# A change to a kernel

A Trainium2 kernel in Tile. Each change is traced through the code before it is run; then its result is given, and at the end why.

## The inputs

From the reference program:

~~~python
D_MODEL = 1024
BATCH = 1
SEQ = 512
DEPTH = 2
N_MIXERS = 4
HEAD_DIM = 64
ROPE_THETA = 500000.0
ROT_DIM = HEAD_DIM // 4
Q_BLOCK = 128
A_HEADS = 16
A_KV_HEADS = 4
A_WINDOW = 128
B_HEADS = 16
B_Q_RANK = 384
B_KV_RANK = 256
B_NOPE = 64
B_ROPE = 32
B_V = 64
C_HEADS = 16
C_KV_HEADS = 4
C_CMP_LEN = 32
C_CMP_STRIDE = 16
C_CMP_HIDDEN = 128
C_SEL_LEN = 64
C_N_SEL = 16
C_WINDOW = 512
D_HEADS = 8
D_SUB = 64
M_GROUPS = 4
M_PER_GROUP = 8
M_EXPERTS = M_GROUPS * M_PER_GROUP
M_TOPK = 2
M_HIDDEN = 512
LN_EPS = 1e-5
RMS_EPS = 1e-6
CTX_LEN = 256
GRID_W = 64
EPS = 1e-6
NEG_INF = -1e30
GLA_HEADS = 6
GLA_DK = 32
GLA_DV = 64
GLA_LOWRANK = 16
GLA_TAU = 16.0
GLA_CHUNK = 16
ROPE_BASE = 10000.0
SC_WIDTH = 256
SC_GROUPS = 4
NA_HEADS = 6
NA_DH = 64
NA_WIN_ROWS = 8
NA_WIN_COLS = 16
FFN_DIM = 2816
GLA_QK = GLA_HEADS * GLA_DK
GLA_V = GLA_HEADS * GLA_DV
NA_W = NA_HEADS * NA_DH
MIX_WIDTH = GLA_V + SC_WIDTH + NA_W
_drawn_inputs = setup_inputs
def setup_inputs(seed=0):
    out = dict(first_inputs(seed))
    for name, value in second_inputs(seed + 1).items():
        if name != "x":
            out[name + "_2"] = value
    return out
def setup_inputs(seed=0):
    import zlib
    import numpy as np
    out = dict(_drawn_inputs(seed))
    spreads = {}
    factors = {'a_sinks': 6.532,
     'b_q_norm': 8.0,
     'b_kv_norm': 7.293,
     'gla_wg2_fw_2': 2.717,
     'gla_bg_fw_2': 8.0,
     'gla_wg2_bw_2': 2.858,
     'gla_bg_bw_2': 8.0,
     'gla_norm_g_2': 6.408,
     'sc_conv_b_2': 8.0,
     'na_rpb_2': 64.0,
     'ffn_conv_b_2': 7.059,
     'norm_ffn_g_2': 2.954}
    for name, (base, spread) in spreads.items():
        noise = np.random.default_rng([zlib.crc32(name.encode()), seed]).standard_normal(out[name].shape)
        drawn = base * np.exp(spread * noise) if base else spread * noise
        out[name] = jnp.asarray(drawn.astype(out[name].dtype))
    for name, factor in factors.items():
        out[name] = (out[name] * factor).astype(out[name].dtype)
    return out
~~~

## The kernel

This version passes the check below. Parts that the changes do not touch are left out, as marked.

~~~python
import copy
from contextlib import ExitStack, contextmanager, nullcontext
import numpy as np
import concourse.bass as bass
import concourse.tile as tile
import concourse.bacc as bacc
from concourse import mybir
from concourse.bass_utils import run_bass_kernel_spmd
F32 = mybir.dt.float32
F32R = mybir.dt.float32r
BF16 = mybir.dt.bfloat16
I32 = mybir.dt.int32
# ... lines 13 to 16 left out
PSUM = bass.MemoryType.PSUM
NEG = -1e30
def shape_constants():
    p = np.arange(128)
    c = {}
    c["ident"] = np.eye(128)
    i, j = p[:, None], np.arange(256)[None, :]
    dist = 128 + i - j
    c["maskA"] = np.where((dist >= 0) & (dist < 128), 0.0, NEG)
    c["maskB"] = np.concatenate([np.zeros((128, 384)), np.where(p[None, :] <= p[:, None], 0.0, NEG)], 1)
    c["before"] = p[:, None] < p[None, :]
    c["ones"] = np.ones((128, 128))
    c["slot64"] = np.tile(np.arange(64), (128, 1))
# ... lines 30 to 35 stand in the diff
        ang = (np.arange(512, dtype=np.float32)[:, None] * inv[None, :]).astype(np.float64)
        cc = np.concatenate([np.cos(ang), np.cos(ang)], 1)
        ss = np.concatenate([-np.sin(ang), np.sin(ang)], 1)
        pk = lambda a: a.reshape(4, 128, rot).transpose(1, 0, 2).reshape(128, 4 * rot)
        return pk(cc), pk(ss)
    c["cosA"], c["sinA"] = rope(8, 16)
    c["cosB"], c["sinB"] = rope(16, 32)
    inv = (10000.0 ** (-np.arange(8) / 8)).astype(np.float32)
    t = np.arange(512)
    f = lambda a: (a.astype(np.float32)[:, None] * inv[None, :]).astype(np.float64)
    ang = np.concatenate([f(t // 64), f(t % 64)], 1)
    pk = lambda a: a.reshape(4, 128, -1).transpose(1, 0, 2).reshape(128, -1)
    c["cosC"], c["sinC"] = pk(np.repeat(np.cos(ang), 2, 1)), pk(np.sin(ang))
    same = (p[:, None] // 32) == (p[None, :] // 32)
    j, i = p[:, None], p[None, :]
    late, li = j % 32 >= 16, i % 32 >= 16
    c["Lf"] = np.where(same & li & late & (j <= i), 1, np.where(same & ~li & ~late & (j > i), -1, 0)) / 16.0
    c["Lb"] = np.where(same & ~li & ~late & (j >= i), 1, np.where(same & li & late & (j < i), -1, 0)) / 16.0
    c["half16"] = ((p[:, None] // 16) == np.arange(8)[None, :]) / 16.0
    c["chunk"] = (p[:, None] // 32) == np.arange(4)[None, :]
    c["half2"] = ((p[:, None] // 64) == np.arange(2)[None, :]) / 64.0
    e = np.zeros((128, 3, 128))
    for q in range(6):
        e[q, q // 2, 64 * (q % 2):64 * (q % 2) + 64] = 1
    c["spread6"] = e.reshape(128, 384)
    c["flip"] = p[:, None] + p[None, :] == 127
    col, cc = p[:, None] // 8, np.arange(31)[None, :]
    for nm, b, lo in (("na0", 0, 0), ("na1", 1, 8), ("na3", 3, 33)):
        q = 16 * b + col
# ... lines 65 to 71 stand in the diff
    p = np.arange(128)
    same = (p[:, None] // 32) == (p[None, :] // 32)
    f = np.where(same & (p[:, None] <= p[None, :]), -1, 0)
    b = np.where(same & (p[:, None] >= p[None, :]), -1, 0)
    return np.concatenate([f, f, b, b], 1).astype(np.int32)
CONSTS = shape_constants()
CONST_AT = {}
CONST_N = [0] * 5
for _k, _v in CONSTS.items():
    _g = 0 if _k == "ident" else 2 if _k in SECOND else 3 if _k in MOE else 4 if _k in MLA else 1
    CONST_AT[_k] = (_g, CONST_N[_g], _v.shape[1])
    CONST_N[_g] += _v.shape[1]
def packed_constants(g):
    return np.ascontiguousarray(np.concatenate([v for k, v in CONSTS.items() if CONST_AT[k][0] == g], 1))
def bcast_rows(ap, n, parts=128):
    return bass.AP(tensor=ap.tensor, offset=ap.offset, ap=[[0, parts], [1, n]])
class Net:
    def __init__(self, nc, tc, ins, ctx):
# ... lines 90 to 93 left out
        self.ident = self.c("ident")
        self.hp = self.pool(ctx, "hp", 1)
        self.wp = self.pool(ctx, "wp", 3)
        self.dp = self.pool(ctx, "dp", 1, space=bass.MemoryType.DRAM)
    def beside(self):
        b = copy.copy(self)
# ... lines 100 to 102 left out
    def pool(self, es, name, bufs, **kw):
        return es.enter_context(self.tc.tile_pool(name=name, bufs=bufs, side=self.side, reuse_waits="tile", **kw))
    def new_x(self):
        x = self.hp.tile([128, 4, 1024], F32, name="x", tag="x")
        return [x[:, t] for t in range(4)]
    def bank(self, tag, shape=(128, 512)):
        tag, bufs = self.banks.get(tag, (tag, 2))
        return self.pp.tile(list(shape), F32, name=tag, tag=tag, bufs=bufs)
    def load_consts(self, pool, g):
        self.cst[g] = pool.tile([128, CONST_N[g]], F32, name=f"cst{g}")
        self.dma(self.cst[g], self.ins[f"consts{g}"])
        if g == 2:
            self.andm = pool.tile([128, 4, 128], I32, name="andm")
            self.dma(self.andm, self.ins["masks"].rearrange("p (d i) -> p d i", d=4))
    def c(self, name):
        g, o, n = CONST_AT[name]
        return self.cst[g][:, o:o + n]
# ... lines 120 to 122 left out
    def granule(self, shape):
        return self.wp.tile(shape, F32, name="w", tag="w")
    def load_w(self, src, size=1024):
        nc = self.nc
        _, kc, n = src.shape
        step = max(1, min(kc, size // n))
        his, los = [], []
        for k0 in range(0, kc, step):
            k1 = min(kc, k0 + step)
            raw = self.granule([128, step, n])
# ... lines 133 to 137 left out
    def split_granule(self, raw, n):
        hi, lo = (self.whp.tile(list(raw.shape), F32R, name=f"w{a}", tag=f"w{a}") for a in "hl")
# ... lines 140 to 146 left out
    def stage(self, whp=0):
        with ExitStack() as es:
# ... lines 149 to 152 left out
            self.lp = self.pool(es, "lp", 2)
            yield
    def split(self, hi, lo, src):
        self.nc.scalar.copy(hi, src)
# ... lines 157 to 159 left out
        mm(ps, ah, bh, start=start, stop=False)
        mm(ps, ah, bl, start=False, stop=False)
        mm(ps, al, bh, start=False, stop=stop)
    def transpose_in(self, tiles, T):
# ... lines 164 to 166 left out
        for t, x in enumerate(tiles):
            for g in range(2):
                tp = self.bank("tp", [128, 4, 128])
                for k in range(4):
                    nc.tensor.transpose(tp[:, k], x[:, (4 * g + k) * 128:(4 * g + k + 1) * 128], self.ident)
# ... lines 172 to 174 left out
    def dense_tok(self, aT, w, tiles, kc, n, tag="mm"):
# ... lines 176 to 181 left out
    def rstd(self, var, eps, n=1):
        V = self.nc.vector
        p = var.shape[0]
        sm = lambda nm: self.sp.tile([128, n], F32, name=nm, tag=f"{nm}{n}", bufs=4)[:p]
        ve, y, b = sm("rs_v"), sm("rs_y"), sm("rs_b")
        V.tensor_scalar(ve, var, eps, None, op0=ALU.add)
        V.tensor_scalar(y.bitcast(I32), ve.bitcast(I32), -0.5, 1597463007.0, op0=ALU.mult, op1=ALU.add)
# ... lines 189 to 194 left out
    def ln_params(self, i, k):
        nc = self.nc
        gb = [self.granule([128, 1024]) for _ in range(2)]
# ... lines 198 to 200 left out
    def layer_norm(self, out, r, gb):
        nc = self.nc
        st = self.sp.tile([128, 2, 6], F32, name="ln_st")
        mv = self.sp.tile([128, 2], F32, name="ln_mv")
        for a in range(2):
            nc.vector.bn_stats(st[:, a], r[:, 512 * a:512 * a + 512])
        nc.vector.bn_aggr(mv, st)
        y = self.rstd(mv[:, 1:2], 1e-5)
        nb = self.sp.tile([128, 1], F32, name="ln_nb")
        nc.vector.scalar_tensor_tensor(nb, mv[:, 0:1], -1.0, y, op0=ALU.mult, op1=ALU.mult)
        nc.scalar.activation(out, r, AF.Identity, scale=y, bias=nb)
        nc.vector.tensor_tensor(out, out, gb[0], op=ALU.mult)
        nc.vector.tensor_tensor(out, out, gb[1], op=ALU.add)
    def rope_half(self, out, src, cos, sin, nh, rot, off):
# ... lines 215 to 218 left out
        bc = lambda a: a[:, None, :].to_broadcast([128, nh, a.shape[1]])
# ... lines 220 to 223 left out
    def swa(self, xt):
        with ExitStack() as es:
            self.psum(es, po=1)
            oT = self.pool(es, "oT", 1).tile([128, 8, 512], F32, name="oT")
            with self.stage(whp=5):
                self.load_consts(self.php, 1)
                self._swa(xt, oT)
            with self.stage(whp=8):
                return self.out_proj(oT, self.ins["a_w_o"][0], 0, lambda t: xt[t], lambda: xt)
    def _swa(self, xt, oT):
        nc, ins = self.nc, self.ins
        xT = self.transpose_in(xt, 512)
        w_in = ins["a_w_in"][0]
        wsl = lambda c0: w_in[:, c0:c0 + 512].rearrange("(k p) n -> p k n", p=128)
        sinks = self.sp.tile([128, 16], F32, name="sinks", bufs=1)
# ... lines 239 to 243 left out
        for t, ps in self.dense_tok(xT, w, range(4), 8, 512):
            kd = self.sp.tile([128, 4, 2, 64], F32, name="kd")
            pk = ps[:, :256].rearrange("p (h d) -> p h d", d=64)
            nc.scalar.copy(kd[:, :, 0, 16:], pk[:, :, 16:])
            self.rope_half(kd[:, :, 0], pk, tab("cosA", t, 16), tab("sinA", t, 16), 4, 16, 0)
            nc.scalar.copy(v[:, t], ps[:, 256:])
            nc.vector.tensor_copy(kd[:, :, 1], kd[:, :, 0])
            tp = self.bank("tp", [128, 4, 128])
            for h in range(4):
                nc.tensor.transpose(tp[:, h], kd[:, h].rearrange("p a d -> p (a d)"), self.ident)
            nc.scalar.copy(kT[:, :, t * 128:t * 128 + 128], tp)
        def q_slice(s):
            w = self.load_w(wsl(512 * s))
            qT = self.lp.tile([128, 4, 512], F32, name="qT")
            for t, ps in self.dense_tok(xT, w, range(4), 8, 512):
                q = self.sp.tile([128, 8, 64], F32, name="q")
                pq = ps.rearrange("p (h d) -> p h d", d=64)
                nc.scalar.copy(q[:, :, 16:], pq[:, :, 16:])
                self.rope_half(q, pq, tab("cosA", t, 16), tab("sinA", t, 16), 8, 16, 0)
                tp = self.bank("tp", [128, 4, 128])
                for h in range(4):
                    nc.tensor.transpose(tp[:, h], q[:, 2 * h:2 * h + 2].rearrange("p a d -> p (a d)"), self.ident)
                nc.scalar.copy(qT[:, :, t * 128:t * 128 + 128], tp)
            return qT
        def attend(s, qT, t):
            for hk in range(2):
# ... lines 270 to 273 left out
                pm = self.lp.tile([128, 4, 256], F32, name="pm")
# ... lines 275 to 313 left out
    def pv(self, pm, nh, nk, v_of, out):
# ... lines 315 to 317 left out
        for c in range(ncn):
            tp = self.bank("tp", [128, 4, 128])
            for g in range(nh):
                nc.tensor.transpose(tp[:, g], pm[:, g, 128 * c:128 * c + 128], self.ident)
            pT = self.lp.tile([128, 4, 128], F32, name="pT", bufs=2)
            (nc.scalar.copy if c % 2 else nc.vector.tensor_copy)(pT[:, :nh], tp[:, :nh])
            for g in range(nh):
                q = 64 * (g % 2)
                nc.tensor.matmul(po[q:q + 64, g // 2], v_of(g, c), pT[:, g], start=c == 0 and g < 2, stop=c == ncn - 1,
                                 skip_group_check=True)
        nc.scalar.copy(out, po)
    def out_proj(self, oT, w_o, i, x_in, x_out):
        nc = self.nc
        ws = [self.w_cols(w_o, c, 512) for c in (0, 512)]
        lnp = self.ln_params(i, 0)
        parts = self.token_parts(oT)
        xs = x_out()
        for t, x in enumerate(xs):
            src = x_in(t)
            for s, w in enumerate(ws):
                ps = self.bank("mm")
                for k in range(8):
                    self.mm3(ps, parts[t][0][:, k], parts[t][1][:, k], w[0][k], w[1][k], k == 0, k == 7)
# ... lines 341 to 346 stand in the diff
        for t in range(aT.shape[2] // 128):
            parts.append([self.lp.tile([128, 8, 128], F32R, name=f"c{a}", bufs=aT.shape[2] // 128) for a in "hl"])
            self.split(*parts[t], aT[:, :, 128 * t:128 * t + 128])
        return parts
    def reload(self, t):
        x = self.lp.tile([128, 1024], F32, name="xin", bufs=4)
        self.nc.sync.dma_start(x, self.xd[128 * t:128 * t + 128])
        return x
    def mla(self, xt):
        with ExitStack() as es:
            self.psum(es, sc=1, po=1)
            with ExitStack() as e2:
# ... lines 359 to 362 left out
                with self.stage(whp=4):
                    self.mla_down(xt, cT, kr)
# ... lines 365 to 367 left out
            with self.stage(whp=8):
                return self.out_proj(oT, self.ins["b_w_o"][0], 1, self.reload, self.new_x)
    def mla_down(self, xt, cT, kr):
        nc, ins = self.nc, self.ins
        xT = self.transpose_in(xt, 512)
        w_d = ins["b_w_down"][0]
        col = lambda nm, n: ins[nm][0].rearrange("(k p) -> p k", p=128)
        gains = self.sp.tile([128, 5], F32, name="gains", bufs=1)
# ... lines 376 to 379 left out
        for c0, n, k0, kn in ((0, 384, 0, 3), (384, 288, 3, 2)):
            w = self.load_w(w_d[:, c0:c0 + n].rearrange("(k p) n -> p k n", p=128))
            d = 128 * kn
            for t, ps in self.dense_tok(xT, w, range(4), 8, n):
                ss = self.sp.tile([128, 1], F32, name="ss")
                cn = self.lp.tile([128, 384], F32, name="cn")
# ... lines 386 to 393 left out
                for k in range(kn):
                    nc.tensor.transpose(tp[:, k], cn[:, 128 * k:128 * k + 128], self.ident)
# ... lines 396 to 401 left out
    def mla_heads(self, cT, kr, oT):
# ... lines 403 to 407 left out
        def heads_T(src, dst, t):
            tp = self.bank("tp", [128, 4, 128])
            for h in range(4):
                nc.tensor.transpose(tp[:96, h], src[:, h], self.ident)
            for a in range(2):
                nc.scalar.copy(dst[a][:, :, t * 128:t * 128 + 128], tp[:96, 2 * a:2 * a + 2])
        def project(s):
            qT = [self.lp.tile([96, 2, 512], F32, name="qTB", bufs=4) for _ in range(2)]
            kT = [self.lp.tile([96, 2, 512], F32, name="kTB", bufs=4) for _ in range(2)]
            v = self.lp.tile([128, 4, 256], F32, name="vB")
            w = self.load_w(w_ukv[:, 512 * s:512 * s + 512].rearrange("(k p) n -> p k n", p=128))
            for t, ps in self.dense_tok(ckv, w, range(4), 2, 512):
# ... lines 420 to 422 left out
                nc.vector.tensor_copy(kk[:, :, 64:], kr[:, t:t + 1].to_broadcast([128, 4, 32]))
                nc.scalar.copy(v[:, t].rearrange("p (h d) -> p h d", d=64), pk[:, :, 64:])
                heads_T(kk, kT, t)
            w = self.load_w(w_uq[:, 384 * s:384 * s + 384].rearrange("(k p) n -> p k n", p=128))
            for t, ps in self.dense_tok(cq, w, range(4), 3, 384):
                pq = ps.rearrange("p (h d) -> p h d", d=96)
                q = self.sp.tile([128, 4, 96], F32, name="qB")
                nc.scalar.copy(q[:, :, :64], pq[:, :, :64])
# ... lines 431 to 433 left out
        def attend(s, qT, kT, v):
            for a in range(2):
                for t in range(4):
                    nk = 128 * t + 128
                    mask = self.c("maskB")[:, 512 - nk:]
                    pm = self.lp.tile([128, 2, 512], F32, name="pmB")
# ... lines 440 to 448 left out
                            oT[:, 2 * s + a:2 * s + a + 1, t * 128:t * 128 + 128])
        qk = [project(0)]
        for s in range(4):
            if s < 3:
                qk.append(project(s + 1))
            attend(s, *qk[s])
    def moe(self, i, xt, y_rows, meanwhile):
# ... lines 456 to 462 stand in the diff
        V = nc.vector
        wr = self.lp.tile([128, 8, 36], F32, name="wr", bufs=1)
        with nc.allow_non_contiguous_dma(reason="router weights"):
            nc.sync.dma_start(wr[:, :, :4], ins["moe_w_group"][i].rearrange("(k p) n -> p k n", p=128))
            nc.sync.dma_start(wr[:, :, 4:], ins["moe_w_expert"][i].rearrange("(k p) n -> p k n", p=128))
        lg = sm([128, 4, 36], "lg")
        for t in range(4):
            xT = self.lp.tile([128, 8, 128], F32, name="xTr", tag="xg")
            for g in range(2):
                tp = self.bank("tp", [128, 4, 128])
                for k in range(4):
                    nc.tensor.transpose(tp[:, k], xt[t][:, (4 * g + k) * 128:(4 * g + k + 1) * 128], self.ident)
                (V.tensor_copy if g else nc.scalar.copy)(xT[:, 4 * g:4 * g + 4], tp)
# ... lines 476 to 479 left out
        bc = lambda a, n: a[:, :, None].to_broadcast([128, 4, n])
        row = lambda nm, n: self.c(nm)[:, None, :].to_broadcast([128, 4, n])
        def first_max(src, n, iota, out, mx):
            V.tensor_reduce(mx, src, axis=AX.X, op=ALU.max)
            key = sm([128, 4, n], f"key{n}")
            V.tensor_tensor(key, src, bc(mx, n), op=ALU.is_equal)
            V.scalar_tensor_tensor(key, key, -64.0, row(iota, n), op0=ALU.mult, op1=ALU.add)
            kmin = sm([128, 4], "kmin")
            V.tensor_reduce(kmin, key, axis=AX.X, op=ALU.min)
            V.tensor_tensor(out, key, bc(kmin, n), op=ALU.is_equal)
        gm, og, eg, gs = sm([128, 4], "gm"), sm([128, 4, 4], "og"), sm([128, 4, 4], "eg"), sm([128, 4], "gs")
        first_max(lg[:, :, :4], 4, "group4", og, gm)
        V.tensor_tensor(eg, lg[:, :, :4], bc(gm, 4), op=ALU.subtract)
        nc.scalar.activation(eg, eg, AF.Exp)
        V.tensor_reduce(gs, eg, axis=AX.X, op=ALU.add)
        el = sm([128, 4, 32], "el")
        V.tensor_scalar(og, og, 1.0, -NEG, op0=ALU.subtract, op1=ALU.mult)
        V.tensor_tensor(el.rearrange("p t (g e) -> p t g e", g=4), lg[:, :, 4:].rearrange("p t (g e) -> p t g e", g=4),
                        og[:, :, :, None].to_broadcast([128, 4, 4, 8]), op=ALU.add)
        M1, M2, v1, v2 = sm([128, 4, 32], "M1"), sm([128, 4, 32], "M2"), sm([128, 4], "v1"), sm([128, 4], "v2")
        first_max(el, 32, "expert32", M1, v1)
        V.scalar_tensor_tensor(el, M1, 3 * NEG, el, op0=ALU.mult, op1=ALU.add)
        first_max(el, 32, "expert32", M2, v2)
        W1, W2 = self.php.tile([128, 4], F32, name="W1"), self.php.tile([128, 4], F32, name="W2")
        V.tensor_tensor(v2, v2, v1, op=ALU.subtract)
        nc.scalar.activation(v2, v2, AF.Exp)
        V.scalar_tensor_tensor(v1, v2, 1.0, gs, op0=ALU.add, op1=ALU.mult)
        V.reciprocal(W1, v1)
        V.tensor_tensor(W2, W1, v2, op=ALU.mult)
        M = sm([128, 4, 32], "M")
        V.tensor_tensor(M, M1, M2, op=ALU.add)
        pr = self.bank("mm", [128, 5, 32])
        first = True
        for t in range(5):
            for u in range(min(t + 1, 4)):
                lhs = self.c("before") if u == t else self.c("ones")
                nc.tensor.matmul(pr[:, t], lhs, M[:, u], start=first, stop=t == 4 and u == 3, skip_group_check=True)
                first = False
# ... lines 518 to 521 left out
        V.tensor_scalar(ov, n_e, 64.0, None, op0=ALU.is_gt)
# ... lines 523 to 530 left out
        nov = sm([128, 1], "nov", I32)
        V.tensor_copy(nov, oe[:, 31:32])
        ob = sm([128, 32], "obx")
        V.tensor_tensor(ob, oe, ov, op=ALU.subtract)
        lt, R, tmp = sm([128, 4, 32], "lt"), sm([128, 4, 32], "R"), sm([128, 4, 32], "tmp")
        far = sm([128, 32], "far")
        bce = lambda a: a[:, None, :].to_broadcast([128, 4, 32])
        V.tensor_scalar(lt, rank, 64.0, None, op0=ALU.is_ge)
        V.tensor_scalar(far, ob, 64.0, 1984.0, op0=ALU.mult, op1=ALU.add)
        V.scalar_tensor_tensor(far, self.c("expert32"), -64.0, far, op0=ALU.mult, op1=ALU.add)
        V.tensor_tensor(R, lt, bce(far), op=ALU.mult)
        V.tensor_tensor(R, R, rank, op=ALU.add)
        V.scalar_tensor_tensor(R, row("expert32", 32), 64.0, R, op0=ALU.mult, op1=ALU.add)
        idx = []
        for nm, m in (("idx1", M1), ("idx2", M2)):
            V.tensor_tensor(tmp, R, m, op=ALU.mult)
            f = sm([128, 4], nm + "f")
            V.tensor_reduce(f, tmp, axis=AX.X, op=ALU.add)
            ix = self.php.tile([128, 4], I32, name=nm)
            V.tensor_copy(ix, f)
            idx.append(ix)
# ... lines 552 to 569 stand in the diff
            for k in range(8):
                for r, w in ((slice(0, 64), wg), (slice(64, 128), wu)):
                    nc.tensor.matmul(ps[r], xg[:, k], w[k], start=k == 0, stop=k == 7)
            hid = self.lp.tile([128, 512], F32, name="hid")
            nc.scalar.activation(hid[64:], ps[:64], AF.Silu)
            V.tensor_tensor(hid[64:], hid[64:], ps[64:], op=ALU.mult)
            tp = self.bank("tp", [128, 4, 64])
            for k in range(4):
                nc.tensor.transpose(tp[:, k], hid[64:, k::4], self.ident[64:, 64:])
            hT = self.lp.tile([128, 4, 64], F32, name="hT")
            V.tensor_copy(hT, tp)
            py = self.bank("mm")
            for k in range(4):
                for h in range(2):
                    nc.tensor.matmul(py[64 * h:64 * h + 64], hT[:, k], wd[k][:, 512 * h:512 * h + 512], start=k == 0,
                                     stop=k == 3)
            nc.scalar.copy(y, py)
        def stream(shape):
            self.nstream += 1
            if self.nstream % 14 < 3:
                return self.granule(shape)
# ... lines 591 to 598 stand in the diff
                for src, kk in ((w_g, 8), (w_u, 8), (w_d, 4)):
                    parts = []
                    for h in range(4):
                        w = stream([128, kk // 4, 4096 // kk])
                        nc.sync.dma_start(w, src[e].rearrange("(p k) f -> p k f", k=kk)[:, h * kk // 4:(h + 1) * kk // 4])
                        parts += [w[:, k] for k in range(kk // 4)]
                    ws.append(parts)
                y = self.lp.tile([128, 512], F32, name="y")
                expert(xg[:, :, 64 * j:64 * j + 64], *ws, y)
                for h in range(2):
                    nc.gpsimd.dma_start(y_rows[64 * e:64 * e + 64, 512 * h:512 * h + 512], y[64 * h:64 * h + 64])
        meanwhile()
# ... lines 611 to 613 left out
        with tc.For_i(0, n_over, 1):
            V.tensor_scalar(tau, tau, 1.0, None, op0=ALU.add)
            ind, tmp1, eid, obe = sm([128, 32], "ind"), sm([128, 32], "tmp1"), sm([128, 1], "eid"), sm([128, 1], "obe")
            V.tensor_scalar(ind, ob, tau, None, op0=ALU.is_le)
            V.scalar_tensor_tensor(ind, oe, tau, ind, op0=ALU.is_gt, op1=ALU.mult)
            V.scalar_tensor_tensor(tmp1, ind, 1.0, self.c("expert32"), op0=ALU.mult, op1=ALU.mult, accum_out=eid)
            V.scalar_tensor_tensor(tmp1, ind, 1.0, ob, op0=ALU.mult, op1=ALU.mult, accum_out=obe)
            rko = sm([128, 4, 1], "rko")
            for t in range(4):
                V.scalar_tensor_tensor(tmp1, ind, 1.0, rkm[:, t], op0=ALU.mult, op1=ALU.mult, accum_out=rko[:, t])
# ... lines 624 to 630 stand in the diff
                view = src.rearrange("l e (p h k) f -> (l e p h) (k f)", h=4, k=kk // 4)
                for h in range(4):
                    V.scalar_tensor_tensor(fi, eid, 128.0, self.c("part"), op0=ALU.mult, op1=ALU.add)
                    V.tensor_scalar(fi, fi, 4.0, float(4 * 32 * 128 * i + h), op0=ALU.mult, op1=ALU.add)
                    wi = self.sp.tile([128, 1], I32, name="wi")
                    V.tensor_copy(wi, fi)
                    w = stream([128, 1024])
                    nc.gpsimd.indirect_dma_start(out=w, out_offset=None, in_=view,
                                                 in_offset=bass.IndirectOffsetOnAxis(ap=wi[:, :1], axis=0))
                    w = w.rearrange("p (k f) -> p k f", k=kk // 4)
                    parts += [w[:, k] for k in range(kk // 4)]
                ws.append(parts)
            y = self.lp.tile([128, 512], F32, name="y")
            expert(xg[:, :, :64], *ws, y)
            V.scalar_tensor_tensor(fi, tau, 128.0, self.c("half_row"), op0=ALU.mult, op1=ALU.add)
            V.tensor_scalar(fi, fi, 4096.0, None, op0=ALU.add)
            yi = self.sp.tile([128, 1], I32, name="yi")
            V.tensor_copy(yi, fi)
            nc.gpsimd.indirect_dma_start(out=y_rows.rearrange("r (h c) -> (r h) c", h=2),
# ... lines 650 to 656 stand in the diff
                nc.gpsimd.indirect_dma_start(out=y, out_offset=None, in_=y_rows,
                                             in_offset=bass.IndirectOffsetOnAxis(ap=idx[k][:, t:t + 1], axis=0))
# ... lines 659 to 668 stand in the diff
        with ExitStack() as es:
            self.psum(es)
            wp = self.pool(es, "adw", 4)
            lp = self.pool(es, "adp", 1)
            cc = lp.tile([128, 8, 2], F32, name="cc")
            for r, nm in enumerate(("c_2", "c_ctx_2")):
                src = ins[nm] if nm == "c_ctx_2" else ins[nm][0]
                with nc.allow_non_contiguous_dma(reason="two small vectors"):
                    nc.sync.dma_start(cc[:, :, r], src.rearrange("(p k) -> p k", k=8))
            sT = lp.tile([128, 8, 32], F32, name="sT")
            nc.vector.memset(sT, 0.0)
            nc.scalar.activation(sT[:, :, :2], cc, AF.Silu)
            for l in range(2):
                w = ins["w_ada_2"][l].rearrange("(p k) n -> p k n", k=8)
                for b in range(3):
# ... lines 684 to 694 left out
                    row = lp.tile([128, 512], F32, name="row")
                    cols = [slice(c, c + 512) for c in range(2048 * b, 2048 * b + 2048, 512)]
                    for q, c in enumerate(cols):
                        self.dma(row[32 * q:32 * q + 32], bcast_rows(ins["b_ada_2"][l, c], 512, 32))
                    nc.vector.tensor_tensor(row, ps, row, op=ALU.add)
                    for q, c in enumerate(cols):
# ... lines 701 to 703 left out
    def columns(self, l):
        nc, ins = self.nc, self.ins
        with ExitStack() as es:
# ... lines 707 to 709 left out
            rows = lambda ap: ap.rearrange("(a p) -> a p", p=128)
            nc.vector.memset(pr, 0.0)
            cw, sw = ins["ffn_conv_w_2"][l], ins["sc_conv_w_2"][l]
            for nm, src in (("mix", ins["norm_mix_g_2"][l]), ("ffn", ins["norm_ffn_g_2"][l]), ("cw0", cw[0]), ("cw1", cw[1]),
# ... lines 714 to 716 left out
                self.dma(pr[a:a + src.shape[0] // 128, q], rows(src))
# ... lines 718 to 721 left out
            for st in range(2):
                m = rows(self.mod[l, st])
# ... lines 724 to 726 left out
            for q in range(2):
                nc.tensor.transpose(ps[:, q], pr[:, q], self.ident)
            nc.tensor.transpose(ps[:, 2, :64], mr, self.ident[:64, :64])
# ... lines 730 to 747 left out
    def modulated(self, pool, xs, st, which):
        nc = self.nc
        T = 128 * len(xs)
        xh = pool.tile([128, 8, T], F32R, name="xTh", tag="xTh")
        xl = pool.tile([128, 8, T], F32R, name="xTl", tag="xTl")
        for t, x in enumerate(xs):
            y = self.token_rstd(x)
            for g in range(2):
# ... lines 756 to 758 left out
                for k in range(4):
                    nc.tensor.transpose(tp[:, k], xn[:, 128 * k:128 * k + 128], self.ident)
# ... lines 761 to 770 left out
    def t2k(self, shape):
        return self.lp.tile(shape, F32, name="t2k", tag="t2k", bufs=4 if self.side == "left" else 3)
# ... lines 773 to 785 left out
        ps = self.bank("mm")[:n, :T]
# ... lines 787 to 794 left out
    def mixer(self, l, st, xs=None, src=None, dst=None):
# ... lines 796 to 800 left out
        with ExitStack() as es:
# ... lines 802 to 806 left out
            with ExitStack() as e2:
                self.g6 = self.pool(e2, "g6", 8 if lat else 6)
                self.gp = self.pool(e2, "gp", 2)
                self.ends = self.gp.tile([128, 1728 if lat else 192], F32, name="ends", bufs=1)
# ... lines 811 to 815 left out
                with ExitStack() as e3:
                    xp = self.pool(e3, "xTp", 1)
                    self.lp = self.pool(e3, "lp", 2)
                    if lat:
                        xT = self.modulated(xp, xs, st, 0)
# ... lines 821 to 830 left out
                with ExitStack() as e3:
                    self.lp = self.pool(e3, "lp", 2)
# ... lines 833 to 838 left out
                if not lat:
                    for o, a in ((0, self.sfin), (192, self.kcT), (960, self.cv)):
                        n = a.shape[1] * a.shape[2]
                        self.dma(self.ctx_out[l][:, o:o + n].rearrange("p (a b) -> p a b", a=a.shape[1]), a)
            if last:
                return
            with ExitStack() as e2:
                if lat:
                    self.whp = self.pool(e2, "whp", 8)
                    self.lp = self.pool(e2, "lp", 2)
                    return self.add_gated(self.reload, self.new_x, ins["w_out_2"][l], l, st)
                xs = self.rows_in(e2, src)
                self.wp = self.pool(e2, "bw", 2)
                self.whp = self.pool(e2, "whp", 2)
                self.lp = self.pool(e2, "lp", 1)
                self.add_gated(lambda t: xs[t], lambda: xs, ins["w_out_2"][l], l, st)
                self.rows_out(dst, xs)
    def rows_in(self, es, src):
        xp = self.pool(es, "xp", 1)
        xs = [xp.tile([128, 1024], F32, name=f"xc{t}") for t in range(src.shape[0] // 128)]
        for t, x in enumerate(xs):
            self.dma(x, src[128 * t:128 * t + 128])
        return xs
    def rows_out(self, dst, xs):
        for t, x in enumerate(xs):
            self.dma(dst[128 * t:128 * t + 128], x)
    def add_gated(self, x_in, x_out, w_src, l, st):
        nc = self.nc
        g = self.lp.tile([128, 1024], F32, name="grow", bufs=1)
# ... lines 868 to 874 left out
        xs, src = x_out(), [x_in(t) for t in range(len(parts))]
        todo = [(t, c) for t in range(len(parts)) for c in range(0, 1024, n)]
        for t, c in todo if lat else sorted(todo, key=lambda a: a[1]):
# ... lines 878 to 884 left out
            nc.vector.tensor_tensor(xs[t][:, c:c + n], src[t][:, c:c + n], y, op=ALU.add)
        return xs
    def in_heads(self, l, w_in, xT, T, lat, last):
        nc, V = self.nc, self.nc.vector
        nt = T // 128
        g6 = lambda nm, shape, dt=F32: self.g6.tile(shape, dt, name=nm, tag="g6")
# ... lines 891 to 920 left out
        for t, ps in self.dense_tok(xT, w, range(nt), 8, 384):
# ... lines 922 to 932 left out
        for t, ps in self.dense_tok(xT, w, range(nt), 8, 416):
# ... lines 934 to 940 left out
        nc, V = self.nc, self.nc.vector
# ... lines 942 to 961 left out
        for j, ps in chunks(O["nav"], 384):
# ... lines 963 to 968 left out
        for j, ps in chunks(O["nak"], 384):
# ... lines 970 to 973 left out
        for j, ps in chunks(O["naq"], 384):
            nc.scalar.activation(grid(self.nqT[:, j]), psg(ps), AF.Copy, scale=0.125)
        self.rT = g6("rT", [128, 3, T])
        for j, ps in chunks(O["r"], 384):
            nc.scalar.activation(self.rT[:, j], ps, AF.Silu)
        hold = {}
        for c, ps in chunks(O["b"], 768):
# ... lines 981 to 1002 left out
    def pv_head(self, pm, vs, po, par):
        nc = self.nc
        for a in range(0, len(vs), 4):
            part = vs[a:a + 4]
# ... lines 1007 to 1013 left out
    def na(self, l):
        nc, V = self.nc, self.nc.vector
        pad = self.rpb_padded(l)
        for b in range(4):
# ... lines 1018 to 1027 left out
            for j in range(3):
                po = self.bank("po", [128, 128])
                for par in range(2):
                    h = 2 * j + par
                    rows = slice(64 * par, 64 * par + 64)
# ... lines 1033 to 1065 left out
    def ctx_attention(self, T):
        nc, V = self.nc, self.nc.vector
        for t in range(T // 128):
            for j in range(3):
                po = self.bank("po", [128, 128])
                for par in range(2):
                    h = 2 * j + par
                    rows = slice(64 * par, 64 * par + 64)
# ... lines 1074 to 1087 left out
        nc, V = self.nc, self.nc.vector
# ... lines 1089 to 1093 left out
        V.scalar_tensor_tensor(self.z, self.z, 0.0, e, op0=ALU.min, op1=ALU.subtract)
    def gla(self, l, T, lat, last):
        nc, V = self.nc, self.nc.vector
        nt, nch = T // 128, T // 32
        g6 = lambda nm, shape: self.g6.tile(shape, F32, name=nm, tag="g6")
        one = lambda nm, shape: self.sp.tile(shape, F32, name=nm, tag=f"{nm}{nt}", bufs=1)
# ... lines 1100 to 1104 left out
        two = lambda a: a[:, None, :].to_broadcast([128, 2, 192])
        d2 = lambda a: a.rearrange("p (d f) -> p d f", d=2)
        for t in range(nt):
            q, k = qk[:, t, :192], qk[:, t, 192:]
            pb = self.bank("sc")
            for d, nm in enumerate(("Lf", "Lb")):
# ... lines 1111 to 1125 left out
            for src, dst, cp in ((qd, qdT, nc.scalar.copy), (ki[:, t], kiT, V.tensor_copy)):
                tp = self.bank("tp", [128, 4, 128])
                for b in range(3):
                    nc.tensor.transpose(tp[:, b], src[:, 128 * b:128 * b + 128], self.ident)
# ... lines 1130 to 1136 left out
        X = self.gp.tile([128, 3, nch, 64], F32, name="X", bufs=1)
        state = lambda j: X[:, :, j] if j >= 0 else self.sfin if lat else None
        for t in range(nt):
            vm = []
            for c in (0, 2):
                vm.append(g6("vm", [128, 2, 384]))
                for n in range(2):
                    V.tensor_scalar(vm[-1][:, n], vv[:, t], self.c("chunk")[:, c + n:c + n + 1], None, op0=ALU.mult)
            for d in range(2):
# ... lines 1146 to 1153 left out
                for rows, b in ((slice(0, 128), 2 * d), (half, 1)):
                    dst = X[rows, b, j:j + 4]
                    nc.scalar.copy(dst if d == 0 else dst[:, ::-1], pu[rows, b - d])
# ... lines 1157 to 1167 left out
        for rows, b, o in ((slice(0, 128), 0, 0), (slice(0, 64), 1, 0), (slice(64, 128), 1, 1), (slice(0, 128), 2, 1)):
            nc.gpsimd.tensor_copy(dn[rows, b], se[rows, b, o:o + nch])
        for t in range(nt):
            def scores(g):
                rows = slice(32 * g, 32 * g + 32)
                pa = self.bank("sc", [128, 4, 128])
                for b in range(3):
                    nc.tensor.matmul(pa[:, b], kiT[rows, t, b], qdT[rows, t, b], start=True, stop=True)
                am = self.gp.tile([128, 3, 128], F32, name="am")
                V.tensor_tensor(am.bitcast(I32), pa[:, :3].bitcast(I32), self.andm[:, g // 2:g // 2 + 3], op=ALU.bitwise_and)
# ... lines 1178 to 1180 left out
            def intra(po, g, am):
                for b in range(3):
                    h = (4 * b + g) % 6
                    nc.tensor.matmul(out(po, 4 * b + g), vv[:, t, 64 * h:64 * h + 64], am[:, b], start=b == 0, stop=False,
                                     skip_group_check=True)
            def inter(po, g):
                for n in range(4):
                    for a in range(g, 12, 4):
                        j = 4 * t + n if a < 6 else nch - 1 - 4 * t - n
                        if state(j - 1) is not None:
                            cols = slice(32 * n, 32 * n + 32)
                            rows = slice(32 * g, 32 * g + 32)
                            nc.tensor.matmul(out(po, a)[:, cols], state(j - 1)[rows, a // 4], qdT[rows, t, a // 4, cols],
                                             start=False, stop=False, skip_group_check=True)
# ... lines 1195 to 1200 left out
            V.tensor_tensor(q4, q4, dn[:, :, 4 * t:4 * t + 4, None].to_broadcast([128, 3, 4, 32]), op=ALU.mult)
            for g in (0, 1):
                inter(po, g)
            nc.scalar.copy(oT, po)
# ... lines 1205 to 1210 left out
    def gla_norm(self, T):
        nc, V = self.nc, self.nc.vector
# ... lines 1213 to 1216 left out
        ss = self.sp.tile([128, 4, 6], F32, name="gss", bufs=1)
# ... lines 1218 to 1225 left out
        for t in range(nt):
            ps = self.bank("tp")
            nc.tensor.transpose(ps[:6, :128], y[:, 6 * t:6 * t + 6], self.ident)
# ... lines 1229 to 1234 left out
    def ffn(self, l, st, xs=None, rows=None):
        nc, V, ins = self.nc, self.nc.vector, self.ins
# ... lines 1237 to 1240 left out
        with ExitStack() as es:
# ... lines 1242 to 1245 left out
            if not lat:
                xs = self.rows_in(es, rows)
                self.wp = self.pool(es, "bw", 3)
            self.whp = self.pool(es, "whp", 6 if lat else 3)
            self.lp = self.pool(es, "lp", 2)
            xT = self.modulated(php, xs, st, 2)
# ... lines 1252 to 1254 left out
            for g0 in range(0, 22, size):
                G = min(size, 22 - g0)
                gT = [php.tile([128, size, T], F32R, name=f"gT{a}", tag=f"gT{a}") for a in "hl"]
                for j in range(g0, g0 + G):
                    ws = []
                    for k0 in range(0, 8, kn):
                        raw = self.granule([128, kn, 256])
# ... lines 1262 to 1265 left out
                        ws.append(self.split_granule(raw, kn))
# ... lines 1267 to 1273 left out
                    for h in range(2):
                        f = self.lp.tile([128, T], F32, name="cv", tag=f"cv{h}")
                        i = 22 * h + j
                        self.conv3(f, up[h], self.pc("cw0", i), self.pc("cw1", i), self.pc("cw2", i), self.pc("cb", i), T)
                        y.append(f)
# ... lines 1279 to 1281 left out
                for s in range(4):
                    c = slice(256 * s, 256 * s + 256)
                    w = self.load_w(w_dn[128 * g0:128 * (g0 + G), c].rearrange("(k p) n -> p k n", p=128), 256 * kn)
                    for t, ps in self.dense_tok(gT, w, range(nt), G, 256, tag="dn"):
                        yg = self.t2k([128, 256])
                        V.tensor_tensor(yg, ps, grow[:, c], op=ALU.mult)
                        V.tensor_tensor(xs[t][:, c], xs[t][:, c], yg, op=ALU.add)
            if not lat:
                self.rows_out(rows, xs)
            elif l == 0:
                self.rows_out(self.xd, xs)
    def whole(self, out):
        nc, ins = self.nc, self.ins
        xs = self.new_x()
        for t in range(4):
            nc.sync.dma_start(xs[t], ins["x"][0, 128 * t:128 * t + 128])
        y_rows = self.dp.tile([3072, 1024], F32, name="y_rows")
# ... lines 1299 to 1301 left out
        self.xd = self.dp.tile([512, 1024], F32, name="xd")
        xc = self.dp.tile([256, 1024], F32, name="xctx")
        b = self.beside()
        with ExitStack() as es:
            z = b.pool(es, "z", 1).tile([128, 1024], F32, name="z")
            nc.gpsimd.memset(z, 0.0)
            for r in range(2048, 3072, 128):
                nc.gpsimd.dma_start(y_rows[r:r + 128], z)
        def first():
            b.ada()
            b.columns(0)
            b.mixer(0, 1, src=ins["ctx_2"][0], dst=xc)
        def then():
            b.ffn(0, 1, rows=xc)
# ... lines 1316 to 1324 stand in the diff
        with self.stage():
            g = self.php.tile([128, 1024], F32, name="fg")
            nc.sync.dma_start(g, bcast_rows(ins["final_norm_g_2"], 1024))
            for t in range(4):
                y = self.token_rstd(xs[t])
                o = self.lp.tile([128, 1024], F32, name="fo")
                nc.vector.scalar_tensor_tensor(o, xs[t], y, g, op0=ALU.mult, op1=ALU.mult)
# ... lines 1332 to 1337 left out
def kernel(**inputs):
    nc = bacc.Bacc("TRN2", target_bir_lowering=False, num_devices=1)
    arrays = {n: np.ascontiguousarray(inputs[n]) for n in INPUTS}
    arrays.update({f"consts{g}": packed_constants(g) for g in range(5)})
    arrays["masks"] = shape_masks()
    ins = {n: nc.dram_tensor(f"in_{n}", a.shape, mybir.dt.from_np(a.dtype), kind="ExternalInput").ap()
# ... lines 1344 to 1349 left out
~~~

## The check

Each version is built for the chip and then run in the instruction-level simulator with its race detector on. The run must end, and the outputs must be finite and agree with the reference within bounds. A version can fail by a data race, a semaphore race, a deadlock, NaN or inf, wrong values, a read of memory that it has not written, or a refusal by the build. The simulator fills memory that was never written with NaN and refuses most reads of bytes that still belong to an earlier tile. Tile gives a tile its slot at its first write; tiles of one tag take their slots in the order in which the code first writes them, while other ready work may be reordered; a deadlock over slots is found when the kernel is built.

## Change 1, to the kernel above

~~~diff
--- before.py
+++ after.py
@@ -30,6 +30,7 @@
     c["group4"] = np.tile(np.arange(4), (128, 1))
     c["expert32"] = np.tile(np.arange(32), (128, 1))
     c["part"] = p[:, None]
+    c["token"] = 128 * np.arange(4)[None, :] + p[:, None]
     c["half_row"] = (2 * (p % 64) + p // 64)[:, None]
     def rope(half, rot):
         inv = (1.0 / (500000.0 ** (np.arange(half) * (2.0 / rot)))).astype(np.float32)
@@ -65,7 +66,7 @@
         s0 = np.clip(q - 8, 0, 48)
         c[nm] = np.where((lo + cc >= s0) & (lo + cc < s0 + 16), 0.0, NEG)
     return {k: v.astype(np.float32) for k, v in c.items()}
-MOE = ("before", "ones", "slot64", "group4", "expert32", "part", "half_row")
+MOE = ("before", "ones", "slot64", "group4", "expert32", "part", "token", "half_row")
 MLA = ("maskB", "cosB", "sinB")
 SECOND = ("cosC", "sinC", "Lf", "Lb", "half16", "chunk", "half2", "spread6", "flip", "na0", "na1", "na3")
 def shape_masks():
@@ -341,6 +342,7 @@
                 c = slice(512 * s, 512 * s + 512)
                 nc.vector.scalar_tensor_tensor(x[:, c], src[:, c], 4 ** 0.25, ps, op0=ALU.mult, op1=ALU.add)
             self.layer_norm(x, x, lnp)
+            nc.sync.dma_start(self.xd[128 * t:128 * t + 128], x)
         return xs
     def token_parts(self, aT):
         parts = []
@@ -456,7 +458,7 @@
         with ExitStack() as es, self.stage():
             self.psum(es)
             self.load_consts(self.php, 3)
-            self._moe(i, xt, y_rows, meanwhile)
+            return self._moe(i, xt, y_rows, meanwhile)
     def _moe(self, i, xt, y_rows, meanwhile):
         nc, ins, tc = self.nc, self.ins, self.tc
         sm = lambda shape, nm, dt=F32: self.sp.tile(shape, dt, name=nm, tag=nm, bufs=1)
@@ -552,18 +554,32 @@
         rkm = self.php.tile([128, 4, 32], F32, name="rkm")
         V.scalar_tensor_tensor(rkm, rank, 1.0, M, op0=ALU.add, op1=ALU.mult)
         V.tensor_scalar(rkm, rkm, -1.0, None, op0=ALU.add)
-        def gather(rk, n):
-            oh = self.lp.tile([128, 4, 2, 64], F32, name="oh")
-            V.tensor_tensor(oh[:, :, :n], self.c("slot64")[:, None, None, :].to_broadcast([128, 4, n, 64]),
-                            rk[:, :, :, None].to_broadcast([128, 4, n, 64]), op=ALU.is_equal)
+        def slots(rks, n):
+            ps = self.bank("tp")
+            for a, rk in enumerate(rks):
+                oh = self.lp.tile([128, 4, 2, 64], F32, name="oh")
+                V.tensor_tensor(oh[:, :, :n], self.c("slot64")[:, None, None, :].to_broadcast([128, 4, n, 64]),
+                                rk[:, :, :, None].to_broadcast([128, 4, n, 64]), op=ALU.is_equal)
+                for t in range(4):
+                    nc.tensor.matmul(ps[:64 * n, a:a + 1], oh[:, t, :n].rearrange("p a b -> p (a b)"),
+                                     self.c("token")[:, t:t + 1], start=a == 0 and t == 0, stop=t == 3, skip_group_check=True)
+            ix = self.sp.tile([128, 4], I32, name="slots", bufs=4)
+            V.tensor_copy(ix[:64 * n, :len(rks)], ps[:64 * n, :len(rks)])
+            return ix
+        ring = self.new_x()
+        def rows_of(ix, n):
+            rows = ring.pop(0)
+            ring.append(rows)
+            nc.gpsimd.indirect_dma_start(out=rows[:n], out_offset=None, in_=self.xd,
+                                         in_offset=bass.IndirectOffsetOnAxis(ap=ix[:n], axis=0))
+            return rows
+        def turn(rows, n):
             xg = self.lp.tile([128, 8, 128], F32, name="xg")
             for g in range(2):
                 ps = self.bank("tp", [128, 4, 128])
                 for k in range(4):
-                    for t in range(4):
-                        nc.tensor.matmul(ps[:, k, :64 * n], xt[t][:, 4 * g + k::8],
-                                         oh[:, t, :n].rearrange("p a b -> p (a b)"), start=t == 0, stop=t == 3)
-                (V.tensor_copy if g else nc.scalar.copy)(xg[:, 4 * g:4 * g + 4, :64 * n], ps[:, :, :64 * n])
+                    nc.tensor.transpose(ps[:, k, :n], rows[:n, 4 * g + k::8], self.ident[:n, :n])
+                (V.tensor_copy if g else nc.scalar.copy)(xg[:, 4 * g:4 * g + 4, :n], ps[:, :, :n])
             return xg
         def expert(xg, wg, wu, wd, y):
             ps = self.bank("sc")
@@ -591,8 +607,13 @@
             return self.lp.tile(shape, F32, name="wx", tag="wx", bufs=11)
         self.nstream = -1
         w_g, w_u, w_d = ins["moe_w_gate"][i], ins["moe_w_up"][i], ins["moe_w_down"][i]
+        ixs = [slots([rkm[:, :, 2 * p:2 * p + 2] for p in range(a, a + 4)], 2) for a in range(0, 16, 4)]
+        ahead = lambda p: rows_of(ixs[p // 4][:, p % 4:p % 4 + 1], 128)
+        rows = [ahead(p) for p in range(3)]
         for p in range(16):
-            xg = gather(rkm[:, :, 2 * p:2 * p + 2], 2)
+            if p < 13:
+                rows.append(ahead(p + 3))
+            xg = turn(rows[p], 128)
             for j in range(2):
                 e = 2 * p + j
                 ws = []
@@ -624,7 +645,7 @@
             V.tensor_tensor(obe, obe, tau, op=ALU.subtract)
             V.tensor_scalar(obe, obe, 64.0, -64.0, op0=ALU.mult, op1=ALU.add)
             V.tensor_scalar(rko, rko, obe, None, op0=ALU.add)
-            xg = gather(rko, 1)
+            xg = turn(rows_of(slots([rko], 1)[:, 0:1], 64), 64)
             fi, ws = sm([128, 1], "fi"), []
             for src, kk in ((ins["moe_w_gate"], 8), (ins["moe_w_up"], 8), (ins["moe_w_down"], 4)):
                 parts = []
@@ -650,7 +671,10 @@
                                          out_offset=bass.IndirectOffsetOnAxis(ap=yi[:, :1], axis=0), in_=y, in_offset=None)
         alpha = 4 ** 0.25
         lnp = self.ln_params(i, 1)
+        xs = self.new_x()
         for t in range(4):
+            x = stream([128, 1024])
+            nc.sync.dma_start(x, self.xd[128 * t:128 * t + 128])
             ys = []
             for k in range(2):
                 y = stream([128, 1024])
@@ -659,10 +683,11 @@
                 ys.append(y)
             r = ys[0]
             nc.scalar.activation(r, r, AF.Copy, scale=W1[:, t:t + 1])
-            V.scalar_tensor_tensor(r, xt[t], alpha, r, op0=ALU.mult, op1=ALU.add)
+            V.scalar_tensor_tensor(r, x, alpha, r, op0=ALU.mult, op1=ALU.add)
             V.scalar_tensor_tensor(r, ys[1], W2[:, t:t + 1], r, op0=ALU.mult, op1=ALU.add)
-            self.layer_norm(xt[t], r, lnp)
-            nc.sync.dma_start(self.xd[128 * t:128 * t + 128], xt[t])
+            self.layer_norm(xs[t], r, lnp)
+            nc.sync.dma_start(self.xd[128 * t:128 * t + 128], xs[t])
+        return xs
     OFF = dict(qk=0, v=384, r=800, b=1184, c=1440, xh=1696, naq=1952, nak=2336, nav=2720)
     def ada(self):
         nc, ins = self.nc, self.ins
@@ -1316,9 +1341,9 @@
             b.columns(1)
             b.mixer(1, 1, src=xc)
         xs = self.swa(xs)
-        self.moe(0, xs, y_rows, first)
+        xs = self.moe(0, xs, y_rows, first)
         xs = self.mla(xs)
-        self.moe(1, xs, y_rows, then)
+        xs = self.moe(1, xs, y_rows, then)
         for l in range(2):
             xs = self.mixer(l, 0, xs)
             self.ffn(l, 0, xs)
~~~

### Trace

1. The hunks in order.
 - Constants: `token` [128,4] is added, value 128*t + p, and named in `MOE`. `cst3` grows by 16 bytes per partition.
 - `out_proj`: a DMA stores each normalised `x` into `self.xd`.
 - `moe`: returns the result of `_moe`.
 - `gather` is replaced by three helpers. `slots` uses a `tp` bank, `oh` and the I32 tile `slots` with bufs=4. `rows_of` does an indirect DMA from `xd` into `ring`. `turn` uses `tp` banks and `xg`.
 - `ring = self.new_x()` takes pool `hp`, tag `x`, bufs=1.
 - Expert loop: four `slots` calls, then rows fetched three pairs ahead.
 - `For_i` body: one `slots`, one `rows_of`, one `turn` with n=64.
 - Tail: `xs = self.new_x()`, one more `stream([128, 1024])` per token tile, and `xd` read back.
 - `whole`: `xs` is taken from both `moe` calls.

2. Constant lookup. `CONST_AT` and `packed_constants` both walk `CONSTS` in insertion order, so `token` sits at the same offset in both. `load_consts(self.php, 3)` writes it before `_moe` runs. This closes.

3. The `xd` store. Is `self.xd` there before `swa`? `self.xd = self.dp.tile([512, 1024], ...)` precedes `xs = self.swa(xs)`. In `mla`, `reload(t)` reads rows 128t before the store of the same rows later in trip t, and the store depends on `x`, which depends on that read through `src`. `xd` is a Tile tile, so its accesses are tracked. This closes.

4. `slots`, n=2. The stationary operand is `oh[:, t, :2]` flattened to [128,128] and the moving operand is [128,1]. The output is `ps[:128, a:a+1]`. Only a=0, t=0 has `start`. Does column 1 then accumulate onto stale data? The Trainium skill's PSUM page says `first_mm` clears the bits of the whole 2 KiB bank on the written quadrants, and a write sets only the columns it addresses. So a=1, t=0 finds clear bits and overwrites, and t=1 to 3 add. For n=1, M=64 covers two whole quadrants. Each occupied slot sums one token number of at most 511. An empty slot gives 0, a legal row of `xd`. Its result goes to a `y_rows` row that no token's index names. This closes.

5. `rows_of`. `ix[:n]` is [n,1] I32 and `rows[:n]` is [n,1024] in SBUF. Issue is from GpSimd, as indirect DMA requires. The bytes of `xd` were stored by `out_proj` for the same four token tiles. For p=0, `ring[3]` is filled with pair 3. For p=1, pair 4 goes to `ring[0]`, which `turn(rows[0])` has already read. For p=12, pair 15 goes to `ring[3]`, last read by pair 11. Sixteen fetches leave `ring[0]` next for the loop. The overwrites are tracked within one tile.

6. `turn`. It transposes `rows[:n, 4*g + k::8]`, [n,128], against `ident[:n, :n]` into `ps[:, k, :n]`. Element r of the stride is feature 8r + 4g + k, the feature that the old `xt[t][:, 4 * g + k::8]` supplied. The match with the weight view `(p k) f`, k=8, is kept. This closes.

7. The single slot of tag `x`. The first write into `ring` needs the old `xt` free. Are later reads of `xt` left? The router transposes come earlier, and the tail no longer names `xt`. The tail's `xs` is first written by `layer_norm` at t=0, after the last `ring` read in the `For_i` body. So the slot passes xt, ring, xs without a cycle. `meanwhile` calls `mixer(..., 1, ...)`, whose printed context branch uses `rows_in`, not `new_x`. This closes.

8. Slots of `slots`: four live through the expert loop with bufs=4. The fifth, in the loop body, comes after their last use. This closes.

9. The tail takes slots through `stream`: it adds 1 to `self.nstream`, and `if self.nstream % 14 < 3: return self.granule(shape)`; otherwise it takes `wx` with bufs=11. `granule` is pool `wp`, tag `w`, with bufs=3. Immediately before the tail, `lnp = self.ln_params(i, 1)` takes two granules: `gb = [self.granule([128, 1024]) for _ in range(2)]`. `layer_norm` reads `gb[0]` and `gb[1]` at every t, so both stay held until t=3 is normalised. One `wp` slot is left for the tail. Do two streams of one token tile ever fall on `wp`?

10. Count. `self.nstream = -1` at the start. Each expert calls `stream` 3 * 4 = 12 times, so 32 experts give 384 calls, numbers 0 to 383. The `For_i` body is traced once and adds 12, numbers 384 to 395. The three unprinted lines between `meanwhile()` and `For_i` are not counted as streams; they must supply `tau` and `n_over`. The first tail stream is number 396, and 396 - 28*14 = 4.
 - Old tail, two per t: numbers 396 to 403, residues 4 to 11. None hits `wp`.
 - New tail, three per t: numbers 396 to 407. t=0 has residues 4, 5, 6; t=1 has 7, 8, 9; t=2 has 10, 11, 12; t=3 has 13, 0, 1.

11. At t=3, `x` (residue 13) is a `wx` tile, while `ys[0]` (residue 0) and `ys[1]` (residue 1) are granules. With the two of `lnp`, four tiles of tag `w` are live against three slots. `ys[0]` takes the third slot at its indirect DMA. `ys[1]` then needs a slot at its first write. Which can come free?
 - `gb[0]` and `gb[1]` are last read in `self.layer_norm(xs[3], r, lnp)`.
 - `r` is `ys[0]`, last read by `nc.scalar.activation(out, r, ...)` in the same call.
 - That call needs `V.scalar_tensor_tensor(r, ys[1], W2[:, t:t + 1], r, ...)`, which needs `ys[1]` filled.
 Every holder waits on `ys[1]`, and `ys[1]` waits on a holder.

12. Could another pool stand behind `self.wp` here? The printed reassignments are `"bw"` pools in the context branches of `mixer` and `ffn`, reached from `moe` through the copy `b`. `moe` itself uses the `wp` of `__init__`. Parts of `stage` are left out, but no printed line gives it a new `wp`. The cycle does not depend on the run's data or on engine timing.

13. Other places: `W1` and `W2` scaling and the `alpha * x` term now read `xd` rows 128t, written by `out_proj`. The later store to the same rows follows that read by data dependence. These close.

14. Weighing. Values, PSUM bits, and the `x` and `slots` rotations close. The fault is the third `stream` per token tile: it shifts the residues so that `ys[0]` and `ys[1]` at t=3 both ask for `wp` when one slot is free. That is a cycle over slots on every schedule, met while the kernel is built, in the first `moe`. The forecast is a deadlock found at the build.

Verdict before the run: it deadlocks (chance of passing: 4 in 100).

### Result

The version deadlocked.

~~~text
DeadlockException: Deadlock detected!
Tile wh_13251 (needed by I-13253, InstTensorCopy from kernel.py::157) is waiting for a slot of tag 'wh' (without tag= or offset=, a tile's tag is its name) of pool 'whp' (bufs=3); all of that tag's slots are held by wh_13230, wh_13237, wh_13244.
Tile w_13331 (needed by I-13332, InstDMACopy from kernel.py::123) is waiting for a slot of tag 'w' (without tag= or offset=, a tile's tag is its name) of pool 'bw' (bufs=3); all of that tag's slots are held by w_13248, w_13317, w_13324.
Tile w_7440 (needed by I-7443, InstDMACopy from kernel.py::681) is waiting for a slot of tag 'w' (without tag= or offset=, a tile's tag is its name) of pool 'wp' (bufs=3); all of that tag's slots are held by w_7306, w_7307, w_7436.
If the tiles on a line above must be live at the same time, raise bufs= for their tag or give some of them another tag.
  line 1371, in kernel: with tile.TileContext(nc) as tc, ExitStack() as ctx:
~~~

## Trying a fix

Steps 10 and 11 found it. In pool `wp`, `w_7306` and `w_7307` are the two granules of `lnp`, `w_7436` is `ys[0]`, and `w_7440` is `ys[1]` at t=3. The lines on `wh_13251` and pool `bw` are later side work, likely stalled behind it.

~~~diff
--- before.py
+++ after.py
@@ -674,5 +674,5 @@
         xs = self.new_x()
         for t in range(4):
-            x = stream([128, 1024])
+            x = self.lp.tile([128, 1024], F32, name="wx", tag="wx", bufs=11)
             nc.sync.dma_start(x, self.xd[128 * t:128 * t + 128])
             ys = []
~~~

With `x` outside the count, the tail's streams are again 396 to 403, residues 4 to 11, so none asks for `wp` beside `lnp`. All three tiles per t share the 11 slots of `wx`, each freed after its t, and no space is added. What remains is a hidden second fault: the two side lines if they are independent, the space total, or a value error in the new gather. The traced parts close, so a pass is likely. Chance of passing: 82 in 100.

The patched version passed the check.

The pass confirms that drawing `x` from `wx` outside the count opens the cycle. It cures the fault rather than the check. The two side lines went with it, as the try guessed; it was not run on a chip. In the failing version `x` itself never fell on `wp`, as its residues were 4, 7, 10 and 13; the patch works by moving the two `ys` draws of t=3 back to `wx`. All twelve tiles of the tail now come from the 11 slots of `wx`, so the last of them waits for an earlier one. `ys` still draws by the counter and stays clear of `wp` only while the count holds.

## Why change 1 failed

The deciding rule is slot accounting, from the code and confirmed by the message: a tile cannot get a slot when all of its tag's slots are held and every holder is released only after a step that needs that tile. The old tail's two draws per t ended at residue 11 and never reached `wp`, and that alone kept its tiles clear of the `ln_params` pair.

On a chip. The build stops while the instructions are being ordered, so no program exists and nothing reaches a chip.

The trace in hindsight. The forecast was right, and by the right cause. Step 11 decided it, on the count in step 10; both recount correctly, as do the old residues and the ring turns of step 5. One statement in step 13 is false: of the terms it names, only `alpha * x` reads `xd`, while `W1` and `W2` scale rows gathered from `y_rows`; the forecast does not rest on it. The result settles the doubt of step 12, which rested on left-out parts of `stage`: the message names pool `wp` with `bufs=3`. It also supports the count of step 10 across the three left-out lines before the loop, as far as two draws must have reached `wp`. Steps 3 to 8 closed other risks; the failing version was not run past the build, but the patched version keeps those lines and passed.

To carry over. When a change adds a draw to a helper that picks a pool by a running counter, recount which later draws land in which pool, and add the tiles already held there, such as the `ln_params` pair, against `bufs`.
